# Four-layer network with LRU, latent-attention and retention mixers plus feed-forward blocks

A Trainium2 kernel in raw Bass, and a series of changes to it. Each change is traced through the code, then its result is given.

The sync engine loads weight panels into a ring of four `RAW` slots. The scalar engine copies each panel to a rounded high part `WH`, GpSimd subtracts to get the low part `WL`, and the tensor engine forms each output tile from three products of high and low parts. Tiles leave through a ring of four PSUM banks that the scalar engine empties, partly into the four staged slots of `ST`, while the vector engine does convolutions, rotations, residuals and normalisation. The mixers and the feed-forward block declare their buffers in separate scopes that reuse the same SBUF space. Order between engines comes from explicit semaphores, most of them tracked by `Count` objects that turn increments into wait values, also inside hardware loops.

## The inputs

The reference program's inputs, by name, type and shape:

~~~text
x: float32 [1, 512, 1024]
positions: int32 [1, 512]
ln1_g: float32 [4, 1024]
ln1_b: float32 [4, 1024]
ln2_g: float32 [4, 1024]
ln2_b: float32 [4, 1024]
ffn_w_up: float32 [4, 1024, 5632]
ffn_conv_w: float32 [4, 3, 5632]
ffn_conv_b: float32 [4, 5632]
ffn_w_down: float32 [4, 2816, 1024]
lru_w_in: float32 [2, 1024, 2048]
lru_conv_w: float32 [2, 4, 1024]
lru_conv_b: float32 [2, 1024]
lru_w_a: float32 [2, 4, 256, 256]
lru_b_a: float32 [2, 4, 256]
lru_w_x: float32 [2, 4, 256, 256]
lru_b_x: float32 [2, 4, 256]
lru_lambda: float32 [2, 1024]
lru_w_out: float32 [2, 1024, 1024]
mla_w_in: float32 [1, 1024, 1056]
mla_q_norm: float32 [1, 768]
mla_kv_norm: float32 [1, 256]
mla_w_uq: float32 [1, 768, 1536]
mla_w_ukv: float32 [1, 256, 2048]
mla_w_out: float32 [1, 1024, 1024]
ret_w_in: float32 [1, 1024, 6144]
ret_gn_g: float32 [1, 2048]
ret_w_out: float32 [1, 2048, 1024]
~~~

## The kernel

This version passes the check below. Parts that the changes do not touch are left out, as marked.

~~~python
from contextlib import ExitStack, contextmanager
import math
import concourse.bass as bass
from concourse import mybir
F32 = mybir.dt.float32
F32R = mybir.dt.float32r
I32 = mybir.dt.int32
ALU = mybir.AluOpType
ACT = mybir.ActivationFunctionType
AX = mybir.AxisListType
P = 128
DEPTH = 4
SEQ = 512
D = 1024
KD = D // P
ALPHA = (2.0 * DEPTH) ** 0.25
LN_EPS = 1e-5
RMS_EPS = 1e-6
TT = SEQ // P
DFF = 2816
NF = DFF // P
LRU_BLOCKS = 4
LRU_C = 8.0
HEADS = 16
NOPE, ROPE, VH = 64, 32, 64
QKH = NOPE + ROPE
Q_LORA, KV_LORA = 768, 256
KQ, KKV = Q_LORA // P, KV_LORA // P
MLA_SCALE = float(QKH) ** -0.5
MASKED = -1e30
CHUNK = 64
RH = 4
RQK, RV = D // RH, 2 * D // RH
EV = RV // P
KR = 2 * D // P
RING = 4
PLAIN_GATES = 3
OUT_PARTS = 4
QT_ORDER = (3, 2, 1, 0)
PAD = 3
PC_LN = 0
PC_LRU = PC_LN + DEPTH * 4 * KD
LRU_COLS = 8 * KD
PC_FFN = PC_LRU + 2 * LRU_COLS
FFN_COLS = 4 * 2 * NF
PC_MLA = PC_FFN + DEPTH * FFN_COLS
PC_RET = PC_MLA + KQ + KKV
PC_RATE = PC_RET + KR
N_PC = PC_RATE + 2 * 2 * KD
ROW_GROUPS = [(4 * DEPTH * KD, PC_LN, [(n, slice(0, DEPTH)) for n in ("ln1_g", "ln1_b", "ln2_g", "ln2_b")])]
# ... lines 51 to 57 left out
N_SMALL = sum(len(v) for _, _, v in ROW_GROUPS) + 1
TWO_PI = 2 * math.pi
ROUND = 1.5 * 2.0 ** 23
# ... lines 61 to 63 left out
PI_CLAMP = 3.1415925
class Count:
    def __init__(self, sem, at=0):
        self.sem, self.at, self.roll = sem, at, 0
    def up(self, n=1):
        self.at += n
        return n
    def next(self, n=1):
        self.at += n
        return self.roll + self.at
    def now(self, more=0):
        return self.roll + (self.at + more)
@contextmanager
def loop(eng, times, per):
    first = [c.at for c, _ in per]
    with eng.Fori(0, times) as i:
        for c, n in per:
            c.roll = i * n
        yield i
    for (c, n), at in zip(per, first):
        assert c.at - at == n, (c.sem.name if hasattr(c.sem, "name") else c.sem, c.at - at, n)
        c.at, c.roll = at + times * n, 0
def col(i, n=1):
    return bass.ds(i, n)
def build(nc, a, out, depth=DEPTH):
    with ExitStack() as ctx:
        build_in(nc, a, out, ctx, depth)
def build_in(nc, a, out, ctx, depth):
    def sem(name):
        return ctx.enter_context(nc.semaphore(name))
    def sb(name, shape, dt=F32, on=ctx):
        return on.enter_context(nc.sbuf_tensor(name, shape, dt))
    XH = sb("x_hi", [P, KD, SEQ], F32R)
    XL = sb("x_lo", [P, KD, SEQ], F32R)
    R = sb("residual", [P, KD, SEQ])
    RAW = sb("w_raw", [P, RING, 8, P])
    WH = sb("w_hi", [P, RING, 8, P], F32R)
    WL = sb("w_lo", [P, RING, 8, P], F32R)
    ST = sb("staged", [P, RING, PAD + SEQ])
    PAR = sb("params", [P, N_PC])
    IDENT = sb("ident", [P, P])
    ONES = sb("ones", [P, P])
    FREQ = sb("freq", [P, 4])
    NM = sb("neg_max", [P, TT])
    NMS = sb("neg_max_scaled", [P, TT])
    RSUM = sb("row_sum", [P, TT])
    RINV = sb("row_sum_inv", [P, TT])
    LAM = sb("lambda_exp", [P, 2, KD])
    LAMT = sb("lambda_tmp", [P, 3, 2, KD])
    NORM = sb("norm_small", [P, 6, TT])
    MEAN, TMP4, VINV, RSTD = (NORM[:, i, :] for i in range(4))
    SUM2 = NORM[:, 4:6, :].rearrange("p a b -> p (a b)")
    WARM = sb("table_ahead", [P, 1])
    MROW = sb("mask_row", [1, P + CHUNK])
    def stage(s, lag=0):
        return ST[:, s, PAD - lag:PAD - lag + SEQ]
    with ExitStack() as s:
        XT = sb("x_tokens", [P, TT, D], on=s)
        ROWS = sb("param_rows", [P, 12, P], on=s)
    with ExitStack() as s:
        U = sb("lru_u", [P, KD, SEQ], on=s)
        A = sb("lru_a", [P, KD, SEQ], on=s)
        I = sb("lru_i", [P, KD, SEQ], on=s)
        GATE = sb("lru_gate", [P, KD, SEQ], on=s)
        UH = sb("lru_u_hi", [P, KD, SEQ], F32R, on=s)
        UL = sb("lru_u_lo", [P, KD, SEQ], F32R, on=s)
        YH, YL = UH, UL
    with ExitStack() as s:
        AG = sb("ffn_gate", [P, SEQ], on=s)
        AU = sb("ffn_up", [P, SEQ], on=s)
        AT = sb("ffn_tmp", [P, SEQ], on=s)
        GH = sb("ffn_h_hi", [P, NF, SEQ], F32R, on=s)
        GL = sb("ffn_h_lo", [P, NF, SEQ], F32R, on=s)
    with ExitStack() as s:
        CNH = sb("c_hi", [P, KD, SEQ], F32R, on=s)
        CNL = sb("c_lo", [P, KD, SEQ], F32R, on=s)
        OH = sb("o_hi", [P, KD, SEQ], F32R, on=s)
        OL = sb("o_lo", [P, KD, SEQ], F32R, on=s)
        QB = sb("q_head", [QKH, 2, SEQ], on=s)
        KB = sb("k_head", [QKH, 2, SEQ], on=s)
        PB = sb("probs", [P, TT, SEQ], on=s)
        PT = sb("probs_t", [P, TT, SEQ], on=s)
        MCOS = sb("mla_cos", [P, SEQ], on=s)
        MSIN = sb("mla_sin", [P, SEQ], on=s)
        ROT = sb("mla_rot", [P, SEQ], on=s)
        VB = sb("v_head", [P, 2, TT, VH], on=s)
    MPOS = PT[:, TT - 1].bitcast(I32)
    with ExitStack() as s:
        sb("under_latents", [P, 2 * KD, SEQ], on=s)
        LAT = sb("latents", [P, KD, SEQ], on=s)
    VM = R[:, :, :].rearrange("p a (b c) -> p (a b c)", b=1).rearrange("p (t f) -> p t f", t=TT)
    with ExitStack() as s:
        RYH = sb("ret_y_hi", [P, KR, SEQ], F32R, on=s)
        RYL = sb("ret_y_lo", [P, KR, SEQ], F32R, on=s)
        QT = sb("ret_q", [P, 2, SEQ], on=s)
        KT = sb("ret_k", [P, 2, SEQ], on=s)
        V = sb("ret_v", [P, TT, RV], on=s)
        SD = sb("ret_scores", [P, TT, SEQ], on=s)
        RTMP = sb("ret_tmp", [P, SEQ], on=s)
        RSQ = sb("ret_square", [P, SEQ], on=s)
        DEC = sb("decay_table", [P, SEQ], on=s)
        RCOS = sb("ret_cos", [P, SEQ], on=s)
    RPOS = RCOS[:, :].bitcast(I32)
    SUMS = {
        "lru": (A[:, 0, :], A[:, 1, :], A[:, 2, :]),
        "ffn": (AG[:, :], AU[:, :], AT[:, :]),
        "mla": (PB[:, 0, :], PB[:, 1, :], PT[:, 0, :]),
        "ret": (QT[:, 0, :], QT[:, 1, :], RSQ[:, :]),
    }
    BANK = [ctx.enter_context(nc.psum_tensor(f"bank{i}", [P, SEQ], F32)) for i in range(8)]
    SUMB = BANK[4:6]
    HEADB = BANK[2:6]
    TURN = BANK[6]
    OB = BANK[7]
    RSIN = OB
    s_raw = [sem(f"raw_loaded{i}") for i in range(RING)]
    s_rawk = [sem(f"raw_second_loaded{i}") for i in range(RING)]
    s_small = sem("small_loaded")
    s_xin = [sem(f"x_loaded{i}") for i in range(KD // 2)]
    s_pos = [sem("mla_pos_loaded"), sem("ret_pos_loaded")]
    s_dec = sem("decay_loaded")
    s_const = sem("consts_made")
    s_pads = sem("pads_zeroed")
    s_hi = sem("w_hi_done")
    s_lo = sem("w_lo_done")
    s_panel = sem("panel_done")
# ... lines 190 to 234 left out
    KINDS = ["lru", "mla", "ret"]
    layers = [(KINDS[i % 3], i // 3, i) for i in range(depth)]
    @block.sync
    def _(sp):
        n_panel = [0]
        lo = Count(s_lo)
        def slot():
            k = n_panel[0]
            n_panel[0] += 1
            if k >= RING:
                sp.wait_ge(s_lo, lo.next())
            return k % RING
        def panel(src, blocks=8, cols=P):
            s, half = slot(), blocks // 2
            sp.dma_start(RAW[:, s, 0:half, 0:cols], src[:, 0:half]).then_inc(s_raw[s], 16)
            sp.dma_start(RAW[:, s, half:blocks, 0:cols], src[:, half:blocks]).then_inc(s_rawk[s], 16)
        def ks(w):
            return w.rearrange("(c p) m -> p c m", p=P)
# ... lines 253 to 281 left out
        def lru(j):
            w = ks(a["lru_w_in"][j])
            def four(i, base):
                for u in range(4):
                    panel(w[:, :, col(base + i * (4 * P) + u * P, P)])
# ... lines 287 to 296 left out
        def mla(j):
# ... lines 298 to 312 left out
            def head(h):
                s = slot()
                sp.dma_start(RAW[:, s, 0:KQ, 0:QKH], wq[:, :, col(h * QKH, QKH)]).then_inc(s_raw[s], 16)
                sp.dma_start(RAW[:, s, KQ:8, 0:NOPE], wk[:, :, col(h * (2 * NOPE), NOPE)]).then_inc(s_rawk[s], 16)
            panels(HEADS // 4, 4, lambda i: [head(i * 4 + u) for u in range(4)])
            wo = ks(a["mla_w_out"][j])
            panels(2, 4, lambda i: [panel(wo[:, :, col(i * (4 * P) + u * P, P)]) for u in range(4)])
        def ret(j):
            w = ks(a["ret_w_in"][j])
            def head(h):
                for u in range(2):
                    panel(w[:, :, col(h * RQK + u * P, P)])
                for u in range(2):
                    panel(w[:, :, col(h * RQK + (D + u * P), P)])
                for base in (2 * D, 4 * D):
                    for u in range(EV):
                        panel(w[:, :, col(h * RV + (base + u * P), P)])
            panels(RH, 4 + 2 * EV, head)
            wo = ks(a["ret_w_out"][j])
            def four(i):
                for u in range(4):
                    for half in range(2):
                        panel(wo[:, 8 * half:8 * half + 8, col(i * (4 * P) + u * P, P)])
# ... lines 336 to 341 left out
            def four(i):
                for u in range(4):
                    for c0 in range(0, NF, 8):
                        c1 = min(NF, c0 + 8)
                        panel(wo[:, c0:c1, col(i * (4 * P) + u * P, P)], c1 - c0)
# ... lines 347 to 353 left out
    def total_panels():
        n = {"lru": 28, "mla": 35, "ret": 64}
        return sum(n[k] + 2 * NF + 8 * ((NF + 7) // 8) for k, _, _ in layers)
    NPAN = total_panels()
    @block.gpsimd
    def _(pool):
# ... lines 360 to 366 left out
        pool.affine_select(out=IDENT[:, :], in_=IDENT[:, :], compare_op=ALU.not_equal, fill=1.0,
                                    base=0, pattern=[[-1, P]], channel_multiplier=1).then_inc(s_const, con.up())
        hi, lo = Count(s_hi), Count(s_lo)
        def part(s):
            pool.wait_ge(s_hi, hi.next())
            pool.tensor_tensor(WL[:, s], RAW[:, s], WH[:, s].bitcast(F32), ALU.subtract).then_inc(s_lo, lo.up())
# ... lines 373 to 378 left out
    def _(pe):
# ... lines 380 to 383 left out
        q, sc, prob, part = Count(s_q), Count(s_sc), Count(s_prob), Count(s_part)
        o, ol, sd = Count(s_o), Count(s_ol), Count(s_sd)
        x_at = [0]
        def take_panel():
            s = lo.at % RING
            pe.wait_ge(s_lo, lo.next())
            return s
        def take_bank():
            b = BANK[bank.at % RING]
            pe.wait_ge(s_evac, bank.next())
            return b
        def product(ps, s, c, m, xh, xl, first, last):
            pe.matmul(ps, WL[:, s, c, 0:m], xh, start=first, stop=False)
            pe.matmul(ps, WH[:, s, c, 0:m], xl, start=False, stop=False)
            return pe.matmul(ps, WH[:, s, c, 0:m], xh, start=False, stop=last)
        def tile(xh, xl, blocks, m=P, ready=None):
            b = take_bank()
            for c in range(blocks):
                if c % 8 == 0:
                    s = take_panel()
                if ready is not None:
                    ready(c)
                last = product(b[0:m, :], s, c % 8, m, xh[:, c, :], xl[:, c, :], c == 0, c == blocks - 1)
                if c % 8 == 7 or c == blocks - 1:
                    last.then_inc(s_panel, panel_c.up())
        def x_ready(c):
            pe.wait_ge(s_x, x_at[0] - KD + c + 1)
        def first_tiles(rows=(P, P, P), xh=XH, xl=XL, ready=x_ready):
            slots, banks = [take_panel() for _ in rows], [take_bank() for _ in rows]
            for c in range(KD):
                ready(c)
                for s, b, m in zip(slots, banks, rows):
                    last = product(b[0:m, :], s, c, m, xh[:, c, :], xl[:, c, :], c == 0, c == KD - 1)
                    if c == KD - 1:
                        last.then_inc(s_panel, panel_c.up())
        def x_tiles(times):
            with loop(pe, times, [(lo, 4), (bank, 4), (panel_c, 4)]):
                for _ in range(4):
                    tile(XH, XL, KD)
        def out_tiles(xh, xl, blocks, ready):
            n = 4 * ((blocks + 7) // 8)
            with loop(pe, 2, [(lo, n), (bank, 4), (panel_c, n)]):
                for u in range(4):
                    tile(xh, xl, blocks, ready=ready if u == 0 else None)
        def token_sums(sources, n, at=0, last=True):
            pe.wait_ge(s_sum, sums.next(n))
            if at == 0:
                pe.wait_ge(s_unturn, unturn.now(1))
            for i, src in enumerate(sources):
                for t in range(TT):
                    c = at + i * TT + t
                    ins = pe.matmul(TURN[:, c:c + 1], src[:, t * P:(t + 1) * P], ONES[:, 0:1], start=True, stop=True)
            if last:
                ins.then_inc(s_stat, stat.up())
        def spread(bank, values):
            for t in range(TT):
                ins = pe.matmul(bank[:, t * P:(t + 1) * P], values[:, t:t + 1].broadcast_to([P, P]), IDENT[:, :],
                                start=True, stop=True)
            return ins
        def spread_mean():
            pe.wait_ge(s_mean, mean.next())
            spread(SUMB[0], MEAN).then_inc(s_bmean, bmean.up())
        def spread_rstd():
            pe.wait_ge(s_std, std.next())
            spread(SUMB[1], RSTD).then_inc(s_brstd, brstd.up())
        def norm(kind):
            s1, s2, square = SUMS[kind]
            token_sums([s1, s2], KD - 1, last=False)
            token_sums([R[:, KD - 1]], 1, at=2 * TT, last=False)
            token_sums([square], 1, at=3 * TT)
            spread_mean()
            spread_rstd()
            x_at[0] += KD
        def take_turn():
            pe.wait_ge(s_unturn, unturn.next())
# ... lines 459 to 467 left out
        def turn_params():
            pe.wait_ge(s_small, 16 * N_SMALL)
            for n, (rows, _, _) in enumerate(ROW_GROUPS):
                b = take_bank()
                pe.transpose(b[:, 0:rows], ROWS[0:rows, n, :], IDENT[0:rows, 0:rows]).then_inc(s_turn, turn.up())
        def lru(j):
            first_tiles()
            if j == 0:
                turn_params()
            for _ in range(KD - 3):
                tile(XH, XL, KD)
            for g in range(LRU_BLOCKS):
                pe.wait_ge(s_u, lru_u[0] + 2 * g + 2)
                s = take_panel()
                for n in range(4):
                    b = take_bank()
                    for k in range(2):
                        c = 4 * (n // 2) + 2 * k + n % 2
                        last = product(b[:, :], s, c, P, UH[:, 2 * g + k, :], UL[:, 2 * g + k, :], k == 0, k == 1)
                    if n == 1:
                        last.then_inc(s_part, part.up())
                last.then_inc(s_panel, panel_c.up())
            lru_u[0] += KD
            x_tiles(2)
            base = yr.at
            first_tiles(xh=YH, xl=YL, ready=lambda c: pe.wait_ge(s_y, base + c + 1))
            for _ in range(KD - 3):
                tile(YH, YL, KD)
            yr.at += KD
            norm("lru")
        lru_u = [0]
        def ffn():
            first_tiles()
            tile(XH, XL, KD)
            x_tiles(NF // 2 - 1)
            base = hid[0]
            out_tiles(GH, GL, NF, lambda c: pe.wait_ge(s_g, base + c + 1))
            hid[0] += NF
            norm("ffn")
        hid = [0]
        def mla():
            first_tiles((P, P, QKH))
            tile(XH, XL, KD)
            token_sums([PT[:, 1, :]], KKV)
            tile(XH, XL, KD)
            spread_rstd()
            for _ in range(KQ - 2):
                tile(XH, XL, KD)
            pe.wait_ge(s_cn, KKV)
            def v_tiles():
                s = take_panel()
                for m in range(4):
                    b = take_bank()
                    for k in range(KKV):
                        last = product(b[:, :], s, 4 * k + m, P, CNH[:, KQ + k, :], CNL[:, KQ + k, :], k == 0, k == KKV - 1)
                last.then_inc(s_panel, panel_c.up())
            def v_turns():
                for m in range(4):
                    b = take_bank()
                    for t in range(TT):
                        ins = pe.transpose(b[:, t * P:(t + 1) * P], PB[:, m, t * P:(t + 1) * P], IDENT[:, :])
                    ins.then_inc(s_turn, turn.up())
# ... lines 530 to 537 left out
            def q_product():
                s = take_panel()
                for c in range(KQ):
                    last = product(BANK[0][0:QKH, :], s, c, QKH, CNH[:, c, :], CNL[:, c, :], c == 0, c == KQ - 1)
                last.then_inc(s_part, part.up())
                return s
            def k_product(s):
                for k in range(KKV):
                    last = product(BANK[1][0:NOPE, :], s, KQ + k, NOPE, CNH[:, KQ + k, :], CNL[:, KQ + k, :],
                                   k == 0, k == KKV - 1)
                last.then_inc(s_panel, panel_c.up())
                bank.at += 2
# ... lines 550 to 584 left out
            head(1, more=False)
            out_tiles(OH, OL, KD, lambda c: pe.wait_ge(s_ol, 1 + c + 1))
            norm("mla")
        def ret():
            n = 4 + 2 * EV
            def turn_v(j):
                pe.wait_ge(s_evac, bank.roll + (RING + bank.at - 1))
                take_turn()
                for t in range(TT):
                    ins = pe.transpose(TURN[:, t * P:(t + 1) * P], R[:, j, t * P:(t + 1) * P], IDENT[:, :])
                ins.then_inc(s_turn, turn.up())
# ... lines 596 to 627 left out
            base = yr.at
            out_tiles(RYH, RYL, KR, lambda c: pe.wait_ge(s_y, base + c + 1))
            yr.at += KR
            norm("ret")
# ... lines 632 to 641 left out
    def _(act):
# ... lines 643 to 655 left out
        def split():
            if hi.at == NPAN:
                return
            s = hi.at % RING
            act.wait_ge(s_raw[s], raw[s].next(16))
            act.wait_ge(s_rawk[s], raw[RING + s].next(16))
            act.activation(WH[:, s], RAW[:, s], ACT.Copy).then_inc(s_hi, hi.up())
        def panels_per(n):
            return [(hi, n), (panel_c, n)] + [(c, 16 * n // RING) for c in raw]
        def used(*evacs):
            act.wait_ge(s_panel, panel_c.next())
            for e in evacs:
                e().then_inc(s_evac, evac.up())
            split()
        def to_stage():
            b, s = BANK[(evac.at - RING) % RING], ev.at % RING
            act.wait_ge(s_ev, ev.next())
            return act.activation(stage(s), b[:, :], ACT.Copy)
        def now(rows=slice(0, P)):
            return BANK[(evac.at - RING) % RING][rows, :]
        def par(c):
            return PAR[:, col(c)]
        for m in range(KD):
            if m < RING:
                split()
            act.wait_ge(s_turn, turn.next())
            act.activation(XH[:, m], now(), ACT.Copy).then_inc(s_xh, xh.up())
            act.activation(R[:, m], now(), ACT.Copy).then_inc(s_evac, evac.up())
        def root():
            act.wait_ge(s_act, step.now())
            act.activation(WARM[:, :], ONES[:, 0:1], ACT.Sqrt).then_inc(s_act, step.up())
            act.wait_ge(s_var, var.next())
            act.activation(RSTD, VINV, ACT.Sqrt).then_inc(s_std, std.up())
        def norm(gain, shift, last=False):
            root()
            for m in range(KD):
                act.wait_ge(s_res, res.next())
                if not last:
                    act.activation(XH[:, m], R[:, m], ACT.Identity, scale=par(gain + m), bias=par(shift + m)).then_inc(s_xh, xh.up())
                    act.wait_ge(s_xh, xh.now())
                act.activation(R[:, m], R[:, m], ACT.Identity, scale=par(gain + m), bias=par(shift + m)).then_inc(s_xr, xr.up())
        def lnorm(which, l, last=False):
            c = PC_LN + 2 * which * DEPTH * KD + l * KD
            norm(c, c + DEPTH * KD, last)
        def x_tiles(times, each, e):
            with loop(act, times, panels_per(each) + [(evac, each), (ev, each if e is to_stage else 0)]):
                for _ in range(each):
                    used(e)
        def out_tiles(blocks, peel=False):
            n = (blocks + 7) // 8
            def body():
                for _ in range(4):
                    for _ in range(n - 1):
                        used()
                    used(to_stage)
            if peel:
                body()
                body()
            else:
                with loop(act, 2, panels_per(4 * n) + [(evac, 4), (ev, 4)]):
                    body()
        def place_params():
            for n, (rows, c0, _) in enumerate(ROW_GROUPS):
                act.wait_ge(s_turn, turn.next())
                act.activation(PAR[:, c0:c0 + rows], now()[:, 0:rows], ACT.Copy).then_inc(s_evac, evac.up())
            act.wait_ge(s_evac, evac.now())
            for j in range(2):
# ... lines 723 to 726 left out
        def lru(j):
# ... lines 728 to 734 left out
            for g in range(LRU_BLOCKS):
                for n, (gate, half) in enumerate(((A, s_part), (I, s_panel))):
                    act.wait_ge(half, (part, panel_c)[n].next())
                    for m in range(2):
                        act.activation(gate[:, 2 * g + m], now(), ACT.Sigmoid,
                                       bias=par(base + (5 + n) * KD + 2 * g + m)).then_inc(s_evac, evac.up())
                split()
            for c in range(KD):
# ... lines 743 to 759 left out
        def angles(cos, sin):
            act.wait_ge(s_rot, rot.next())
            act.activation(sin, sin, ACT.Sin).then_inc(s_trig, trig.up())
            act.activation(cos, cos, ACT.Sin).then_inc(s_trig, trig.up())
# ... lines 764 to 776 left out
        def mla():
            act.dma_start(MPOS[:, :], a["positions"].broadcast_to([P, SEQ])).then_inc(s_pos[0], 16)
            for m in range(KQ, KD):
                used(lambda: act.activation(LAT[:, m], now(), ACT.Copy))
            used(lambda: act.activation(KB[NOPE:QKH, 0], now(slice(NOPE, QKH)), ACT.Copy))
            def hi_part(m):
                act.wait_ge(s_hin, hin.next())
                act.activation(CNH[:, m], LAT[:, m], ACT.Copy).then_inc(s_hout, hout.up())
            used(lambda: act.activation(LAT[:, 0], now(), ACT.Copy))
            root()
            for m in range(KQ, KD):
                hi_part(m)
            for m in range(1, KQ):
                used(lambda: act.activation(LAT[:, m], now(), ACT.Copy))
                if m == KQ // 2:
                    angles(MCOS[:, :], MSIN[:, :])
            def v_tile(m):
                act.activation(PB[:, m], now(), ACT.Copy).then_inc(s_evac, evac.up())
            def v_turn(m, half):
                act.wait_ge(s_turn, turn.next())
                f = (4 * half + m) * P
                act.activation(VM[:, :, f:f + P], now().rearrange("p (t f) -> p t f", t=TT), ACT.Copy).then_inc(s_evac, evac.up())
            act.wait_ge(s_panel, panel_c.next())
            for m in range(4):
                v_tile(m)
            split()
            root()
            for m in range(4):
                v_turn(m, 0)
            hi_part(0)
            hi_part(1)
            hi_part(2)
            act.wait_ge(s_panel, panel_c.next())
            v_tile(0)
            v_tile(1)
            hi_part(3)
            v_tile(2)
            v_tile(3)
            split()
            hi_part(4)
            v_turn(0, 1)
            v_turn(1, 1)
            hi_part(5)
            v_turn(2, 1)
            v_turn(3, 1)
            def k_product(u):
                act.wait_ge(s_panel, panel_c.next())
                act.activation(KB[0:NOPE, u % 2], BANK[1][0:NOPE, :], ACT.Copy).then_inc(s_evac, evac.up())
                split()
            def q_product(u):
                act.wait_ge(s_part, part.next())
                act.activation(QB[:, u % 2], BANK[0][0:QKH, :], ACT.Copy).then_inc(s_evac, evac.up())
            def head(u, pair, more=True):
                for qt in QT_ORDER:
                    kv = (qt + 1) * P
                    act.wait_ge(s_max, mx.next())
                    act.activation(PB[:, qt, 0:kv], HEADB[qt][:, 0:kv], ACT.Exp, scale=MLA_SCALE,
                                   bias=NMS[:, qt:qt + 1], accum_out=RSUM[:, qt:qt + 1]).then_inc(s_exp, exp_c.up())
                if more:
                    q_product(u + 1)
                for qt in QT_ORDER:
# ... lines 838 to 855 left out
            out_tiles(KD)
        def ret():
            n = 4 + 2 * EV
            with loop(act, RH, panels_per(n) + [(evac, n + EV), (ev, 4), (turn, EV), (unturn, EV), (yr, EV), (o, EV), (dec, 16),
# ... lines 860 to 862 left out
                for _ in range(4):
                    used(to_stage)
                act.wait_ge(s_y, yr.now())
                def place(j):
                    act.wait_ge(s_turn, turn.next())
                    act.activation(V[:, :, j * P:(j + 1) * P], TURN[:, :].rearrange("p (t f) -> p t f", t=TT), ACT.Copy).then_inc(s_unturn, unturn.up())
# ... lines 869 to 887 left out
        for kind, j, l in layers:
            if kind == "lru":
                lru(j)
            else:
                (mla if kind == "mla" else ret)()
            lnorm(0, l)
            ffn(l, l == depth - 1, layers[l + 1][0] if l < depth - 1 else None)
        for m in range(KD):
            act.wait_ge(s_turn, turn.next())
            act.activation(XT[:, :, m * P:(m + 1) * P], now().rearrange("p (t f) -> p t f", t=TT), ACT.Copy).then_inc(s_evac, evac.up())
        for part in range(OUT_PARTS):
            sl = slice(part * (D // OUT_PARTS), (part + 1) * (D // OUT_PARTS))
            act.wait_ge(s_evac, evac.now(-(OUT_PARTS - 1 - part) * (KD // OUT_PARTS)))
            act.dma_start(out[0, :, sl].rearrange("(t p) d -> p t d", p=P), XT[:, :, sl]).then_inc(s_store, 16)
        act.wait_ge(s_store, 16 * OUT_PARTS)
    @block.vector
    def _(dve):
        evac, ev, step = Count(s_evac, RING), Count(s_ev, RING), Count(s_dve)
        res, xr, xh, x, sums = Count(s_res), Count(s_xr), Count(s_xh), Count(s_x), Count(s_sum)
        stat, mean, bmean, brstd = Count(s_stat), Count(s_mean), Count(s_bmean), Count(s_brstd)
        var, hin, hout = Count(s_var), Count(s_hin), Count(s_hout)
        gelu, g_c, u_c, iu, ta = Count(s_gelu), Count(s_g), Count(s_u), Count(s_iu), Count(s_ta)
        mul, sq, yr, rot, trig = Count(s_mul), Count(s_sq), Count(s_y), Count(s_rot), Count(s_trig)
        cn, kpe, q, sc, mx, exp_c = Count(s_cn), Count(s_kpe), Count(s_q), Count(s_sc), Count(s_max), Count(s_exp)
        prob, oh, ol, sd, dec = Count(s_prob), Count(s_oh), Count(s_ol, 1), Count(s_sd, 2), Count(s_dec)
        staged = [0]
        dve.sem_inc(s_ev, RING)
        dve.sem_inc(s_ol, 1)
        dve.sem_inc(s_sd, 2)
        def par(c):
            return PAR[:, col(c)]
        def next_stage():
            s = staged[0] % RING
            staged[0] += 1
            return s
        dve.memset(ST[:, :, 0:PAD], 0.0).then_inc(s_dve, step.up())
        dve.wait_ge(s_dve, step.now())
        for m in range(KD):
            dve.wait_ge(s_xh, xh.next())
            dve.wait_ge(s_evac, evac.next())
            dve.tensor_tensor(XL[:, m], R[:, m], XH[:, m].bitcast(F32), ALU.subtract).then_inc(s_x, x.up())
            dve.wait_ge(s_x, x.now())
        def square(kind, tile, done):
            dve.tensor_tensor(SUMS[kind][2], tile, tile, ALU.mult).then_inc(done.sem, done.up())
            dve.wait_ge(done.sem, done.now())
        def add_sums(kind, tile):
            s1, s2, t = SUMS[kind]
            dve.tensor_tensor(s1, s1, tile, ALU.add).then_inc(s_dve, step.up())
            dve.wait_ge(s_dve, step.now())
            square(kind, tile, step)
            dve.tensor_tensor(s2, s2, t, ALU.add).then_inc(s_sum, sums.up())
            dve.wait_ge(s_sum, sums.now())
        def clear_sums(kind):
            dve.memset(SUMS[kind][0], 0.0).then_inc(s_dve, step.up())
            dve.wait_ge(s_dve, step.now())
            dve.memset(SUMS[kind][1], 0.0).then_inc(s_dve, step.up())
            dve.wait_ge(s_dve, step.now())
# ... lines 945 to 963 left out
        def inverse_rms(n):
            dve.wait_ge(s_stat, stat.next())
            dve.tensor_scalar(TMP4, TURN[:, 0:TT], 1.0 / n, RMS_EPS, ALU.mult, ALU.add).then_inc(s_dve, step.up())
            dve.wait_ge(s_dve, step.now())
            dve.reciprocal(VINV, TMP4).then_inc(s_var, var.up())
            dve.wait_ge(s_var, var.now())
            dve.wait_ge(s_brstd, brstd.next())
        def residual(kind):
            clear_sums(kind)
            for m in range(KD):
                dve.wait_ge(s_evac, evac.next())
                s = next_stage()
                if kind in ("mla", "ret"):
                    dve.scalar_tensor_tensor(stage(s), XH[:, m].bitcast(F32), ALPHA, stage(s), ALU.mult, ALU.add).then_inc(s_dve, step.up())
                    dve.wait_ge(s_dve, step.now())
                x = XL[:, m].bitcast(F32) if kind in ("mla", "ret") else R[:, m]
                dve.scalar_tensor_tensor(R[:, m], x, ALPHA, stage(s), ALU.mult, ALU.add).then_inc(s_ev, ev.up())
                dve.wait_ge(s_ev, ev.now())
                if m < KD - 1:
# ... lines 983 to 987 left out
        def norm(last=False):
            inverse_std(D, parts=2)
            dve.wait_ge(s_bmean, bmean.next())
            def lo(m):
                dve.wait_ge(s_xr, xr.next())
                dve.tensor_tensor(XL[:, m], R[:, m], XH[:, m].bitcast(F32), ALU.subtract).then_inc(s_x, x.up())
                dve.wait_ge(s_x, x.now())
            for m in range(KD):
                dve.tensor_tensor(R[:, m], R[:, m], SUMB[0][:, :], ALU.subtract).then_inc(s_dve, step.up())
                dve.wait_ge(s_dve, step.now())
                if m == 0:
                    dve.wait_ge(s_brstd, brstd.next())
                dve.tensor_tensor(R[:, m], R[:, m], SUMB[1][:, :], ALU.mult).then_inc(s_res, res.up())
                dve.wait_ge(s_res, res.now())
                if m and not last:
                    lo(m - 1)
            if not last:
                lo(KD - 1)
        def conv(dst, s, taps, w, b):
            dve.tensor_scalar(dst, stage(s), par(w(0)), par(b), ALU.mult, ALU.add).then_inc(s_dve, step.up())
            dve.wait_ge(s_dve, step.now())
            for lag in range(1, taps):
                done = ev if lag == taps - 1 else step
                dve.scalar_tensor_tensor(dst, stage(s, lag), par(w(lag)), dst, ALU.mult, ALU.add).then_inc(done.sem, done.up())
                dve.wait_ge(done.sem, done.now())
        def decay_rates():
# ... lines 1014 to 1040 left out
        def lru(j):
# ... lines 1042 to 1058 left out
            for c in range(KD):
                dve.wait_ge(s_ta, ta.next())
                dve.tensor_tensor(stage(3), A[:, c], A[:, c], ALU.mult).then_inc(s_dve, step.up())
                dve.wait_ge(s_dve, step.now())
                dve.scalar_tensor_tensor(I[:, c], stage(3), 1.0, I[:, c], ALU.add, ALU.mult).then_inc(s_mul, mul.up())
                dve.wait_ge(s_mul, mul.now())
            for c in range(KD):
# ... lines 1066 to 1076 left out
                dve.wait_ge(s_dve, step.now())
                dve.tensor_copy(YH[:, c], U[:, c]).then_inc(s_dve, step.up())
                dve.wait_ge(s_dve, step.now())
                dve.tensor_tensor(YL[:, c], U[:, c], YH[:, c].bitcast(F32), ALU.subtract).then_inc(s_y, yr.up())
                dve.wait_ge(s_y, yr.now())
            residual("lru")
        def ffn(l, last, before):
# ... lines 1084 to 1129 left out
        def mla_rope(t, done):
            dve.sem_inc(s_go, 1)
            dve.stream_shuffle(ROT[rows, :], t, swap).then_inc(s_dve, step.up())
            dve.wait_ge(s_dve, step.now())
            dve.tensor_tensor(ROT[rows, :], ROT[rows, :], MSIN[rows, :], ALU.mult).then_inc(s_dve, step.up())
            dve.wait_ge(s_dve, step.now())
            dve.tensor_tensor(t, t, MCOS[rows, :], ALU.mult).then_inc(s_dve, step.up())
            dve.wait_ge(s_dve, step.now())
            dve.tensor_tensor(t, t, ROT[rows, :], ALU.add).then_inc(done.sem, done.up())
            dve.wait_ge(done.sem, done.now())
        def mla():
# ... lines 1141 to 1144 left out
            def add_square(m):
                dve.wait_ge(s_evac, evac.next())
                acc = PT[:, 2] if m < KQ else PT[:, 1]
                dve.tensor_tensor(PT[:, 0], LAT[:, m], LAT[:, m], ALU.mult).then_inc(s_dve, step.up())
                dve.wait_ge(s_dve, step.now())
                dve.tensor_tensor(acc, acc, PT[:, 0], ALU.add).then_inc(s_sum, sums.up())
                dve.wait_ge(s_sum, sums.now())
            def lo(m):
                dve.wait_ge(s_hout, hout.next())
                dve.tensor_tensor(CNL[:, m], LAT[:, m], CNH[:, m].bitcast(F32), ALU.subtract).then_inc(s_cn, cn.up())
                dve.wait_ge(s_cn, cn.now())
            def latents(tiles):
                for m in tiles:
                    dve.scalar_tensor_tensor(LAT[:, m], LAT[:, m], par(PC_MLA + m), SUMB[1][:, :], ALU.mult, ALU.mult).then_inc(s_hin, hin.up())
                    dve.wait_ge(s_hin, hin.now())
                    if m != tiles[0]:
                        lo(m - 1)
                lo(tiles[-1])
# ... lines 1163 to 1170 left out
            mla_rope(KB[rows, 0], step)
            dve.tensor_copy(KB[rows, 1], KB[rows, 0]).then_inc(s_kpe, kpe.up())
            dve.wait_ge(s_kpe, kpe.now())
            for m in range(KQ):
                add_square(m)
            inverse_rms(Q_LORA)
            latents(range(KQ))
            evac.at += 2 * KD
            def new_q(h, i=0):
                dve.wait_ge(s_evac, evac.next())
                mla_rope(QB[rows, h % 2], q)
                evac.at += 1
                dve.tensor_copy(VB[:, h % 2], VM[:, :, col(i * (4 * VH) + h * VH, VH)]).then_inc(s_dve, step.up())
                dve.wait_ge(s_dve, step.now())
            def o_lo(h, i=0):
                dve.wait_ge(s_oh, oh.next())
                hi_o, lo_o = (t[:, col(i * 2 + h // 2)].rearrange("p a b -> p (a b)") for t in (OH, OL))
                dve.tensor_tensor(lo_o, OB[:, :], hi_o.bitcast(F32), ALU.subtract).then_inc(s_ol, ol.up())
                dve.wait_ge(s_ol, ol.now())
            def head(h, i=0):
                for n in range(TT + 1):
                    if n < TT:
                        qt = QT_ORDER[n]
                        dve.wait_ge(s_sc, sc.next())
                        dve.tensor_reduce(NM[:, qt:qt + 1], HEADB[qt][:, 0:(qt + 1) * P], AX.X, ALU.max).then_inc(s_dve, step.up())
                        dve.wait_ge(s_dve, step.now())
                        dve.tensor_scalar(NMS[:, qt:qt + 1], NM[:, qt:qt + 1], -MLA_SCALE, None, ALU.mult).then_inc(s_max, mx.up())
                        dve.wait_ge(s_max, mx.now())
                    if n == 1 and h % 2 == 0 and h:
                        o_lo(h - 1, i)
                    if n:
                        qt = QT_ORDER[n - 1]
                        dve.wait_ge(s_exp, exp_c.next())
                        dve.reciprocal(RINV[:, qt:qt + 1], RSUM[:, qt:qt + 1]).then_inc(s_dve, step.up())
                        dve.wait_ge(s_dve, step.now())
                        p = PB[:, qt, 0:(qt + 1) * P]
                        dve.tensor_scalar(p, p, RINV[:, qt:qt + 1], None, ALU.mult).then_inc(s_prob, prob.up())
                        dve.wait_ge(s_prob, prob.now())
                if h < HEADS - 1:
                    new_q(h + 1, i)
            dve.wait_ge(s_evac, evac.now())
            new_q(0)
            head(0)
            head(1)
            with loop(dve, HEADS // 4 - 1, [(evac, 8), (q, 4), (sc, 16), (mx, 16), (exp_c, 16), (prob, 16), (oh, 2), (ol, 2),
                                            (step, 4 * (3 + 1 + 4 + 4))]) as i:
                for u in range(4):
# ... lines 1218 to 1221 left out
            residual("mla")
        def ret():
            n = 4 + 2 * EV
            with loop(dve, RH, [(evac, n + EV), (ev, 4), (q, 2), (dec, 16), (sc, TT), (sd, TT), (sums, EV), (stat, 1), (mean, 1),
                                (bmean, 1), (var, 1), (brstd, 1), (hin, EV), (hout, EV), (yr, EV),
                                (step, 2 * 3 + 2 + 2 * EV + 3 + 2 * EV)]) as i:
                for t in (QT, KT):
                    dve.wait_ge(s_evac, evac.next(2))
                    s1, s2 = next_stage(), next_stage()
                    dve.tensor_tensor(t[:, 0], stage(s1), RCOS[:, :], ALU.mult).then_inc(s_dve, step.up())
                    dve.wait_ge(s_dve, step.now())
                    dve.tensor_tensor(RTMP[:, :], stage(s2), RSIN[:, :], ALU.mult).then_inc(s_dve, step.up())
                    dve.wait_ge(s_dve, step.now())
                    dve.tensor_tensor(t[:, 0], t[:, 0], RTMP[:, :], ALU.subtract).then_inc(s_dve, step.up())
                    dve.wait_ge(s_dve, step.now())
                    dve.tensor_tensor(t[:, 1], stage(s1), RSIN[:, :], ALU.mult).then_inc(s_ev, ev.up())
                    dve.wait_ge(s_ev, ev.now())
                    dve.tensor_tensor(RTMP[:, :], stage(s2), RCOS[:, :], ALU.mult).then_inc(s_ev, ev.up())
                    dve.wait_ge(s_ev, ev.now())
                    dve.tensor_tensor(t[:, 1], t[:, 1], RTMP[:, :], ALU.add).then_inc(s_q, q.up())
                    dve.wait_ge(s_q, q.now())
                dve.wait_ge(s_dec, dec.next(16))
# ... lines 1244 to 1257 left out
                def lo(j):
                    dve.wait_ge(s_hout, hout.next())
                    y_hi, y_lo = (t[:, col(i * EV + j)].rearrange("p a b -> p (a b)") for t in (RYH, RYL))
                    dve.tensor_tensor(y_lo, R[:, j], y_hi.bitcast(F32), ALU.subtract).then_inc(s_y, yr.up())
                    dve.wait_ge(s_y, yr.now())
                for j in range(EV):
                    dve.tensor_tensor(R[:, j], R[:, j], SUMB[0][:, :], ALU.subtract).then_inc(s_dve, step.up())
# ... lines 1265 to 1280 left out
def constants():
    import numpy as np
    def freq(d):
        return (10000.0 ** (-np.arange(0, d, 2, dtype=np.float64) / d)).astype(np.float32)
    f = np.zeros((P, 4), np.float32)
    f[:, 0] = np.tile(freq(ROPE), 2 * P // ROPE)
    f[:, 1] = freq(RQK)
    f[:, 2] = np.tile(np.repeat([-1.0, 1.0], ROPE // 2), P // ROPE)
# ... lines 1289 to 1292 left out
def kernel(**inputs):
# ... lines 1294 to 1298 left out
    aps = {n: nc.dram_tensor(n, v.shape, mybir.dt.from_np(v.dtype), kind="ExternalInput").ap() for n, v in arrays.items()}
    out = nc.dram_tensor("out", (1, SEQ, D), F32, kind="ExternalOutput").ap()
# ... lines 1301 to 1304 left out
~~~

## The check

Each version is built for the chip and then run in the instruction-level simulator with its race detector on. The run must end, and the outputs must be finite and agree with the reference within bounds. A version can fail by a data race (a PSUM bank conflict among them), a semaphore race, a deadlock, NaN or inf, wrong values, a read of memory that it has not written, or a refusal by the build. The simulator fills memory that was never written with NaN and refuses most reads of bytes that still belong to an earlier tile.

## Change 1, to the kernel above

~~~diff
--- before.py
+++ after.py
@@ -490,9 +490,7 @@
             lru_u[0] += KD
             x_tiles(2)
             base = yr.at
-            first_tiles(xh=YH, xl=YL, ready=lambda c: pe.wait_ge(s_y, base + c + 1))
-            for _ in range(KD - 3):
-                tile(YH, YL, KD)
+            out_tiles(YH, YL, KD, lambda c: pe.wait_ge(s_y, base + c + 1))
             yr.at += KD
             norm("lru")
         lru_u = [0]
~~~

The lru output projection on the tensor engine now runs `out_tiles(YH, YL, KD, ...)`, a loop of two four-tile passes, instead of `first_tiles` followed by `KD - 3` calls of `tile`. Two things are to be checked: whether panel slots, banks and `s_panel` counts still match what the scalar engine consumes, and whether the `s_y` waits cover each read of `YH` and `YL` in both passes.

With `blocks` equal to `KD` = 8, `n = 4 * ((blocks + 7) // 8)` is 4, and two trips make eight tiles. Each `tile` calls `take_bank` once and `take_panel` once, at `c` = 0, and raises `s_panel` once, at `c % 8 == 7`. That is eight of each, against three from `first_tiles` and `KD - 3` = 5 from `tile`, so the tensor engine still uses 8 + 4 + 8 + 8 = 28 panels, the `"lru": 28` of `total_panels`. Four banks and four panels per trip are one full turn of `RING`, so the traced `BANK[bank.at % RING]` and `lo.at % RING` name the right slots in both trips.

The vector engine finishes `YH[:, c]`, waits on `s_dve`, then writes `YL[:, c]` and raises `s_y`, so `base + c + 1` covers both parts. The `u == 0` tile waits for all eight counts. Tiles 1 to 3 follow it, and the Trainium skill's TensorE page has matmuls start in program order. `base` is a plain integer, so trip two repeats waits on counts already reached. Every read is covered.

Verdict: it passes the check.

Result: the version passed the check.

## Change 2, to the kernel above

~~~diff
--- before.py
+++ after.py
@@ -160,7 +160,6 @@
         V = sb("ret_v", [P, TT, RV], on=s)
         SD = sb("ret_scores", [P, TT, SEQ], on=s)
         RTMP = sb("ret_tmp", [P, SEQ], on=s)
-        RSQ = sb("ret_square", [P, SEQ], on=s)
         DEC = sb("decay_table", [P, SEQ], on=s)
         RCOS = sb("ret_cos", [P, SEQ], on=s)
     RPOS = RCOS[:, :].bitcast(I32)
@@ -168,7 +167,7 @@
         "lru": (A[:, 0, :], A[:, 1, :], A[:, 2, :]),
         "ffn": (AG[:, :], AU[:, :], AT[:, :]),
         "mla": (PB[:, 0, :], PB[:, 1, :], PT[:, 0, :]),
-        "ret": (QT[:, 0, :], QT[:, 1, :], RSQ[:, :]),
+        "ret": (QT[:, 0, :], QT[:, 1, :], RTMP[:, :]),
     }
     BANK = [ctx.enter_context(nc.psum_tensor(f"bank{i}", [P, SEQ], F32)) for i in range(8)]
     SUMB = BANK[4:6]
~~~

The change deletes the `RSQ` buffer and makes `RTMP` the square scratch of the `ret` entry in `SUMS`. Two things are to be checked: whether the addresses that `DEC` and `RCOS` now take hold no live bytes of other phases' buffers, such as `GL`, when they are filled, and whether every earlier use of `RTMP` is finished before `square` writes it.

Count rows of `SEQ` floats, 2048 bytes per partition. `AG`, `AU` and `AT` take rows 0 to 2, `GH` 3 to 24 and `GL` 25 to 46, since `NF` is 22. The ret scope starts at the same base: `RYH` and `RYL` fill 0 to 31, `QT` and `KT` 32 to 35, `V` 36 to 39, `SD` 40 to 43, `RTMP` 44. Without `RSQ`, `DEC` is row 45 and `RCOS` row 46, which is `GL[:, 21]`.

The vector engine's `ret` reads `RCOS` in its first instruction, behind a wait on `s_evac` only. The positions therefore enter `RPOS` before `ret`, and `ffn`, which is handed the next layer's kind, runs just ahead. At row 47 this DMA shared no byte with the buffers of the feed-forward scope and owed their accesses no order. At row 46 it owes one through `s_pos[1]`, and the diff adds no wait. The load and the write of `GL[:, 21]` meet unordered: a data race.

`RTMP` itself is safe: its last rotation read raises `s_q`, awaited before `square` can issue.

Verdict: it fails with a data race.

Result: the version failed with a data race.

~~~text
RaceCondition: Single-core race (core 0)
WRITE(ffn_h_lo) without proper synchronization with prior op WRITE(ret_cos) that updates ret_pos_loaded to 16, but this WRITE only waited on ret_pos_loaded >= 0. The prior op is SDMA packets on HWDGE queue of Activation (qActDynamicHW) engines 0,1,2,3,4,5,6,7,8,9,10,11,12,13,14,15 (#1 on engine 0).
Prior Instruction I-8715 : ACT DMACopy out=[dt.int32@ret_cos_set:[[512, 128], [1, 512]]] in=[dt.int32@positions_set:[[0, 128], [1, 512]]] queue=qActDynamicHW mode=Copy oob_is_err=True cce_op=AluOpType.bypass single_packet=False ant_dge_precooked=True  update:S[ret_pos_loaded]+=16
[cut]
~~~

## Change 3, on top of change 1

~~~diff
--- before.py
+++ after.py
@@ -160,7 +160,6 @@
         V = sb("ret_v", [P, TT, RV], on=s)
         SD = sb("ret_scores", [P, TT, SEQ], on=s)
         RTMP = sb("ret_tmp", [P, SEQ], on=s)
-        RSQ = sb("ret_square", [P, SEQ], on=s)
         DEC = sb("decay_table", [P, SEQ], on=s)
         RCOS = sb("ret_cos", [P, SEQ], on=s)
     RPOS = RCOS[:, :].bitcast(I32)
@@ -168,7 +167,7 @@
         "lru": (A[:, 0, :], A[:, 1, :], A[:, 2, :]),
         "ffn": (AG[:, :], AU[:, :], AT[:, :]),
         "mla": (PB[:, 0, :], PB[:, 1, :], PT[:, 0, :]),
-        "ret": (QT[:, 0, :], QT[:, 1, :], RSQ[:, :]),
+        "ret": (QT[:, 0, :], QT[:, 1, :], RTMP[:, :]),
     }
     BANK = [ctx.enter_context(nc.psum_tensor(f"bank{i}", [P, SEQ], F32)) for i in range(8)]
     SUMB = BANK[4:6]
@@ -408,12 +407,12 @@
                     last.then_inc(s_panel, panel_c.up())
         def x_ready(c):
             pe.wait_ge(s_x, x_at[0] - KD + c + 1)
-        def first_tiles(rows=(P, P, P), xh=XH, xl=XL, ready=x_ready):
+        def first_tiles(rows=(P, P, P)):
             slots, banks = [take_panel() for _ in rows], [take_bank() for _ in rows]
             for c in range(KD):
-                ready(c)
+                x_ready(c)
                 for s, b, m in zip(slots, banks, rows):
-                    last = product(b[0:m, :], s, c, m, xh[:, c, :], xl[:, c, :], c == 0, c == KD - 1)
+                    last = product(b[0:m, :], s, c, m, XH[:, c, :], XL[:, c, :], c == 0, c == KD - 1)
                     if c == KD - 1:
                         last.then_inc(s_panel, panel_c.up())
         def x_tiles(times):
@@ -802,19 +801,14 @@
             for m in range(4):
                 v_turn(m, 0)
             hi_part(0)
-            hi_part(1)
-            hi_part(2)
             act.wait_ge(s_panel, panel_c.next())
-            v_tile(0)
-            v_tile(1)
-            hi_part(3)
-            v_tile(2)
-            v_tile(3)
+            for m in range(4):
+                v_tile(m)
+                hi_part(m + 1)
             split()
-            hi_part(4)
             v_turn(0, 1)
             v_turn(1, 1)
-            hi_part(5)
+            hi_part(KQ - 1)
             v_turn(2, 1)
             v_turn(3, 1)
             def k_product(u):
@@ -1194,7 +1188,7 @@
                         dve.wait_ge(s_dve, step.now())
                         dve.tensor_scalar(NMS[:, qt:qt + 1], NM[:, qt:qt + 1], -MLA_SCALE, None, ALU.mult).then_inc(s_max, mx.up())
                         dve.wait_ge(s_max, mx.now())
-                    if n == 1 and h % 2 == 0 and h:
+                    if n == 0 and h % 2 == 0 and h:
                         o_lo(h - 1, i)
                     if n:
                         qt = QT_ORDER[n - 1]
~~~

The change replaces `RSQ` with `RTMP` and frees its space, fixes `first_tiles` to `XH`, `XL` and `x_ready`, interleaves `v_tile` with `hi_part`, and calls `o_lo` at `n == 0`. Two things are to be checked: whether `o_lo`'s `s_oh` wait can be met at that point, and whether the addresses `DEC` and `RCOS` now take are free of live data, such as `GL`, when filled.

At `n == 0` the vector engine has sent one of head `h`'s four `s_max` counts when `o_lo` waits; at `n == 1` it had sent two. The scalar engine's `head` opens with four `s_max` waits in a row. An `s_oh` raised behind them would have left the version it starts from stuck at two of four, so `s_oh` for head `h - 1` comes ahead of that loop and needs none of head `h`'s counts. The wait can be met.

In rows of 2048 bytes, `GL` covers 25 to 46: three rows of `AG`, `AU`, `AT`, then 22 of `GH`, come first. The ret scope, from the same base, puts `RTMP` at 44 after 32 + 4 + 4 + 4 rows. With `RSQ` gone, `DEC` moves to 45 and `RCOS` from 47, past `GL`, onto 46, which is `GL[:, 21]`.

`ret` on the vector engine reads `RCOS` at once, so the positions are loaded into `RPOS` before it, in the feed-forward phase. That DMA reports through `s_pos[1]`, and the diff puts no such wait before the write of `GL[:, 21]`. The two writes race on those bytes.

Verdict: it fails with a data race.

Result: the version failed with a data race.

~~~text
RaceCondition: Single-core race (core 0)
WRITE(ffn_h_lo) without proper synchronization with prior op WRITE(ret_cos) that updates ret_pos_loaded to 16, but this WRITE only waited on ret_pos_loaded >= 0. The prior op is SDMA packets on HWDGE queue of Activation (qActDynamicHW) engines 0,1,2,3,4,5,6,7,8,9,10,11,12,13,14,15 (#1 on engine 0).
Prior Instruction I-8557 : ACT DMACopy out=[dt.int32@ret_cos_set:[[512, 128], [1, 512]]] in=[dt.int32@positions_set:[[0, 128], [1, 512]]] queue=qActDynamicHW mode=Copy oob_is_err=True cce_op=AluOpType.bypass single_packet=False ant_dge_precooked=True  update:S[ret_pos_loaded]+=16
[cut]
~~~

## Change 4, to the kernel above

~~~diff
--- before.py
+++ after.py
@@ -168,7 +168,7 @@
         "lru": (A[:, 0, :], A[:, 1, :], A[:, 2, :]),
         "ffn": (AG[:, :], AU[:, :], AT[:, :]),
         "mla": (PB[:, 0, :], PB[:, 1, :], PT[:, 0, :]),
-        "ret": (QT[:, 0, :], QT[:, 1, :], RSQ[:, :]),
+        "ret": (QT[:, 0, :], QT[:, 1, :], RTMP[:, :]),
     }
     BANK = [ctx.enter_context(nc.psum_tensor(f"bank{i}", [P, SEQ], F32)) for i in range(8)]
     SUMB = BANK[4:6]
~~~

The `ret` entry of `SUMS` now names `RTMP` as its square scratch instead of `RSQ`, whose allocation stays in place. Two things are to be checked: whether every earlier use of `RTMP` in the head loop is finished before `square` writes it, and whether the last square stays in `RTMP` until `token_sums` has read it.

In the head loop the rotation writes and reads `RTMP` twice for `QT` and twice for `KT`, on the vector engine, with a wait after every instruction on the semaphore it raises. The last read, `dve.tensor_tensor(t[:, 1], t[:, 1], RTMP[:, :], ALU.add)`, raises `s_q`, and `dve.wait_ge(s_q, q.now())` holds back whatever that engine issues next, `square` included. In `add_sums`, the addition that reads the square raises `s_sum` and is awaited too, so a following rotation overwrites only a square already added.

The tensor engine's `norm("ret")` takes the last square by `token_sums([square], 1, at=3 * TT)`, behind its own `s_sum` wait. `DEPTH` = 4 gives lru, mla, ret, lru, so no second ret layer rotates into `RTMP`. Its bytes are row 44 of 2048, which is `GL[:, 19]` in the feed-forward scope. Hidden values for that row come from tiles that the tensor engine multiplies after `norm("ret")`, and the Trainium skill's TensorE page has matmuls complete in program order. The square outlives its reader, and since `RSQ` stays allocated, no address moves.

Verdict: it passes the check.

Result: the version passed the check.

## Change 5, to the kernel above

~~~diff
--- before.py
+++ after.py
@@ -804,19 +804,14 @@
             for m in range(4):
                 v_turn(m, 0)
             hi_part(0)
-            hi_part(1)
-            hi_part(2)
             act.wait_ge(s_panel, panel_c.next())
-            v_tile(0)
-            v_tile(1)
-            hi_part(3)
-            v_tile(2)
-            v_tile(3)
+            for m in range(4):
+                v_tile(m)
+                hi_part(m + 1)
             split()
-            hi_part(4)
             v_turn(0, 1)
             v_turn(1, 1)
-            hi_part(5)
+            hi_part(KQ - 1)
             v_turn(2, 1)
             v_turn(3, 1)
             def k_product(u):
@@ -1196,7 +1191,7 @@
                         dve.wait_ge(s_dve, step.now())
                         dve.tensor_scalar(NMS[:, qt:qt + 1], NM[:, qt:qt + 1], -MLA_SCALE, None, ALU.mult).then_inc(s_max, mx.up())
                         dve.wait_ge(s_max, mx.now())
-                    if n == 1 and h % 2 == 0 and h:
+                    if n == 0 and h % 2 == 0 and h:
                         o_lo(h - 1, i)
                     if n:
                         qt = QT_ORDER[n - 1]
~~~

In mla, the scalar engine now alternates the second group of `v_tile` calls with `hi_part` calls, and the vector engine calls `o_lo` at `n == 0` instead of `n == 1`. Two things are to be checked: whether each `s_hin` wait can be met in the new order of `v_tile`, `hi_part` and `split`, and whether `s_oh` can arrive before the vector engine's later `s_max` increments.

`latents(range(KQ))` raises `s_hin` for tile `m`, then runs `lo(m - 1)`, which waits on `s_hout`. Tiles 0 and 1 need no reply; from tile 2 on, the count needs the reply of `hi_part(m - 2)`. The scalar engine still calls `hi_part` for 0 to 5 in rising order, the last as `KQ - 1`, so each reply precedes its need. The `s_panel` wait now follows `hi_part(0)` alone, but of the latents `v_tiles` reads only `CNH[:, KQ + k, :]` and its low part, guarded by `pe.wait_ge(s_cn, KKV)`, and its four banks were emptied by `v_turn(m, 0)`. `hi_part` touches neither bank nor `s_evac`, and `split` behind `hi_part(4)` feeds no `s_hin`.

`OH` is filled from `OB`, a PSUM bank that GpSimd cannot reach by the Trainium skill's PSUM page, and the vector engine waits on `s_oh` for it, so the scalar engine fills it. Its `head` opens with four `s_max` waits in a row. The kernel's `o_lo` at `n == 1` waits with two sent, so an `s_oh` behind those four would never have come. It lies ahead of them. The move holds back one `s_max` and the `s_dve` in front of it, so one sent suffices.

Verdict: it passes the check.

Result: the version passed the check.
